# Slot pools for the residual tiles of the final gated-output stage, with the output-projection and norm stages that feed it

A Trainium2 kernel in Tile, reviewed for correctness before it was run.

## The reference

~~~python
import jax, jax.numpy as jnp
from jax import lax
import numpy as np
D_MODEL = 2048
BATCH = 1
SEQ = 1024
DEPTH = 1
D_MIX = D_MODEL
D_GMLP = D_MIX // 2
D_LRU = D_MIX - D_GMLP
CHUNK = 128
GMLP_HEAD_DIM = 128
N_GMLP_HEADS = D_GMLP // GMLP_HEAD_DIM
LRU_BLOCK = 128
N_LRU_BLOCKS = D_LRU // LRU_BLOCK
CONV_WIDTH = 4
LRU_C = 8.0
D_PLE = 256
EPS = 1e-6
D_IN_PROJ = 3 * D_GMLP + 2 * D_LRU
kernel_name = "hymba_gmlp_rglru_sandwich_ple"
def rmsnorm(x, g):
    xf = x.astype(jnp.float32)
    y = xf * lax.rsqrt(jnp.mean(xf * xf, axis=-1, keepdims=True) + EPS)
    return (y * g.astype(jnp.float32)).astype(x.dtype)
def layernorm(x, g, b):
    xf = x.astype(jnp.float32)
    mu = jnp.mean(xf, axis=-1, keepdims=True)
    xc = xf - mu
    y = xc * lax.rsqrt(jnp.mean(xc * xc, axis=-1, keepdims=True) + EPS)
    return (y * g.astype(jnp.float32) + b.astype(jnp.float32)).astype(x.dtype)
def gmlp_branch(u, v, ln_g, ln_b, w_s, b_s):
    bsz, s, _ = v.shape
    u = jax.nn.gelu(u)
    v = layernorm(jax.nn.gelu(v), ln_g, ln_b)
    vc = v.reshape(bsz, s // CHUNK, CHUNK, N_GMLP_HEADS, GMLP_HEAD_DIM)
    causal = jnp.tril(jnp.ones((CHUNK, CHUNK), dtype=bool))
    w = jnp.where(causal[None], w_s, jnp.zeros_like(w_s))
    mixed = jnp.einsum('hts,bcshd->bcthd', w, vc) + jnp.transpose(b_s)[None, None, :, :, None]
    return u * mixed.reshape(bsz, s, D_GMLP)
def _lin_rec_combine(left, right):
    a_l, b_l = left
    a_r, b_r = right
    return a_l * a_r, a_r * b_l + b_r
def rglru_branch(xb, conv_w, conv_b, w_a, b_a, w_x, b_x, lam):
    bsz, s, c = xb.shape
    xc = lax.conv_general_dilated(
        xb, conv_w, window_strides=(1,), padding=[(CONV_WIDTH - 1, 0)],
        dimension_numbers=('NWC', 'WIO', 'NWC'), feature_group_count=c) + conv_b
    xh = xc.reshape(bsz, s, N_LRU_BLOCKS, LRU_BLOCK)
    r = jax.nn.sigmoid(jnp.einsum('bshi,hij->bshj', xh, w_a) + b_a).reshape(bsz, s, c)
    i = jax.nn.sigmoid(jnp.einsum('bshi,hij->bshj', xh, w_x) + b_x).reshape(bsz, s, c)
    log_a = -LRU_C * r.astype(jnp.float32) * jax.nn.softplus(-lam.astype(jnp.float32))
    a = jnp.exp(log_a)
    mult = jnp.sqrt(-jnp.expm1(2.0 * log_a))
    is_first = (jnp.arange(s) == 0)[None, :, None]
    mult = jnp.where(is_first, jnp.ones_like(mult), mult)
    bt = mult * (i * xc).astype(jnp.float32)
    _, h = lax.associative_scan(_lin_rec_combine, (a, bt), axis=1)
    return h.astype(xb.dtype)
def setup_inputs(seed: int = 0) -> dict:
    key = jax.random.key(seed)
    ks = jax.random.split(key, 24)
    f32 = jnp.float32
    n = lambda k, shape, scale: jax.random.normal(k, shape, f32) * scale
    gain = lambda k, shape: 1.0 + 0.01 * jax.random.normal(k, shape, f32)
    x = jax.random.normal(ks[0], (BATCH, SEQ, D_MODEL), f32)
    p = jax.random.normal(ks[1], (DEPTH, BATCH, SEQ, D_PLE), f32)
    pre_g = gain(ks[2], (DEPTH, D_MODEL))
    w_in = n(ks[3], (DEPTH, D_MODEL, D_IN_PROJ), D_MODEL ** -0.5)
    gmlp_ln_g = gain(ks[4], (DEPTH, D_GMLP))
    gmlp_ln_b = n(ks[5], (DEPTH, D_GMLP), 0.01)
    gmlp_ws = n(ks[6], (DEPTH, N_GMLP_HEADS, CHUNK, CHUNK), CHUNK ** -0.5)
    gmlp_bs = gain(ks[7], (DEPTH, N_GMLP_HEADS, CHUNK))
    conv_w = n(ks[8], (DEPTH, CONV_WIDTH, 1, D_LRU), CONV_WIDTH ** -0.5)
    conv_b = n(ks[9], (DEPTH, D_LRU), 0.01)
    w_a = n(ks[10], (DEPTH, N_LRU_BLOCKS, LRU_BLOCK, LRU_BLOCK), LRU_BLOCK ** -0.5)
    b_a = n(ks[11], (DEPTH, N_LRU_BLOCKS, LRU_BLOCK), 0.01)
    w_x = n(ks[12], (DEPTH, N_LRU_BLOCKS, LRU_BLOCK, LRU_BLOCK), LRU_BLOCK ** -0.5)
    b_x = n(ks[13], (DEPTH, N_LRU_BLOCKS, LRU_BLOCK), 0.01)
    a0 = jax.random.uniform(ks[14], (DEPTH, D_LRU), f32, 0.9, 0.999)
    s0 = a0 ** (1.0 / LRU_C)
    lam = jnp.log(s0) - jnp.log1p(-s0)
    gmlp_out_g = gain(ks[15], (DEPTH, D_GMLP))
    lru_out_g = gain(ks[16], (DEPTH, D_LRU))
    w_out = n(ks[17], (DEPTH, D_MIX, D_MODEL), D_MIX ** -0.5)
    post_g = gain(ks[18], (DEPTH, D_MODEL))
    w_pe = n(ks[19], (DEPTH, D_PLE, D_MODEL), D_PLE ** -0.5)
    w_pg = n(ks[20], (DEPTH, D_MODEL, D_MODEL), D_MODEL ** -0.5)
    return {"x": x, "p": p, "pre_g": pre_g, "w_in": w_in, "gmlp_ln_g": gmlp_ln_g,
            "gmlp_ln_b": gmlp_ln_b, "gmlp_ws": gmlp_ws, "gmlp_bs": gmlp_bs,
            "conv_w": conv_w, "conv_b": conv_b, "w_a": w_a, "b_a": b_a, "w_x": w_x,
            "b_x": b_x, "lam": lam, "gmlp_out_g": gmlp_out_g, "lru_out_g": lru_out_g,
            "w_out": w_out, "post_g": post_g, "w_pe": w_pe, "w_pg": w_pg}
def reference(x, p, pre_g, w_in, gmlp_ln_g, gmlp_ln_b, gmlp_ws, gmlp_bs, conv_w, conv_b,
              w_a, b_a, w_x, b_x, lam, gmlp_out_g, lru_out_g, w_out, post_g, w_pe, w_pg):
    h = x
    splits = [D_GMLP, 2 * D_GMLP, 3 * D_GMLP, 3 * D_GMLP + D_LRU]
    for l in range(DEPTH):
        hn = rmsnorm(h, pre_g[l])
        z = hn @ w_in[l]
        u, v, gate_a, xb, gate_b = jnp.split(z, splits, axis=-1)
        ya = gmlp_branch(u, v, gmlp_ln_g[l], gmlp_ln_b[l], gmlp_ws[l], gmlp_bs[l]) * jax.nn.silu(gate_a)
        yb = rglru_branch(xb, conv_w[l], conv_b[l], w_a[l], b_a[l], w_x[l], b_x[l], lam[l]) * jax.nn.silu(gate_b)
        y = jnp.concatenate([rmsnorm(ya, gmlp_out_g[l]), rmsnorm(yb, lru_out_g[l])], axis=-1)
        h = h + rmsnorm(y @ w_out[l], post_g[l])
        h = h + (p[l] @ w_pe[l]) * jax.nn.sigmoid(h @ w_pg[l])
    return h
_first_inputs = setup_inputs
def setup_inputs(seed=0):
    import zlib
    import numpy as np
    out = dict(_first_inputs(seed))
    spreads = {}
    factors = {'pre_g': 53.273,
     'gmlp_ln_g': 200.0,
     'gmlp_ln_b': 200.0,
     'gmlp_bs': 200.0,
     'b_a': 64.0,
     'b_x': 54.028,
     'gmlp_out_g': 200.0,
     'lru_out_g': 200.0,
     'post_g': 200.0,
     'conv_b': 29.205,
     'p': 3.674,
     'w_pe': 3.685,
     'w_pg': 5.263}
    for name, (base, spread) in spreads.items():
        noise = np.random.default_rng([zlib.crc32(name.encode()), seed]).standard_normal(out[name].shape)
        drawn = base * np.exp(spread * noise) if base else spread * noise
        out[name] = __import__('jax').numpy.asarray(drawn.astype(out[name].dtype))
    for name, factor in factors.items():
        out[name] = (out[name] * factor).astype(out[name].dtype)
    return out
_narrow_inputs = setup_inputs
def setup_inputs(seed=0):
    out = dict(_narrow_inputs(seed))
    wider = {'gmlp_ln_g': 12.0,
     'gmlp_ln_b': 12.0,
     'gmlp_bs': 10.88,
     'b_a': 3.78,
     'b_x': 3.71,
     'gmlp_out_g': 8.8,
     'lru_out_g': 8.5,
     'post_g': 6.13}
    for name, times in wider.items():
        mean = out[name].mean()
        out[name] = (mean + times * (out[name] - mean)).astype(out[name].dtype)
    return out
_drawn_inputs = setup_inputs
def setup_inputs(seed=0):
    import zlib
    import numpy as np
    out = dict(_drawn_inputs(seed))
    spreads = {}
    factors = {}
    for name, (base, spread) in spreads.items():
        noise = np.random.default_rng([zlib.crc32(name.encode()), seed]).standard_normal(out[name].shape)
        drawn = base * np.exp(spread * noise) if base else spread * noise
        out[name] = __import__('jax').numpy.asarray(drawn.astype(out[name].dtype))
    for name, factor in factors.items():
        out[name] = (out[name] * factor).astype(out[name].dtype)
    return out
~~~

## The kernel before

This version deadlocked:

~~~text
DeadlockException: Deadlock detected!
Tile h_10432 (needed by I-10433, InstDMACopy from kernel.py::139) is waiting for a slot of tag 'ld' of pool 'work' (bufs=4); all of that tag's slots are held by hz_10412, hz_10415, hz_10422, hz_10425.
Tile w_hl_10793 (needed by I-10794, InstActivation from kernel.py::82) is waiting for a slot of tag 'hl' of pool 'work' (bufs=3); all of that tag's slots are held by w_hl_10550, w_hl_10648, w_hl_10729.
If the tiles on a line above must be live at the same time, raise bufs= for their tag or give some of them another tag.
  line 1001, in kernel: with tile.TileContext(nc) as tc:
~~~

Parts that the change does not touch are left out, as marked.

~~~python
from contextlib import ExitStack
import concourse.bass as bass
import concourse.tile as tile
from concourse import mybir
from concourse.masks import make_identity
from concourse._compat import with_exitstack
F32 = mybir.dt.float32
F32R = mybir.dt.float32r
AF = mybir.ActivationFunctionType
ALU = mybir.AluOpType
P = 128
T = 1024
D = 2048
TH = 512
NH = 8
NC = 4
EPS = 1e-6
N_RAW = 5
N_HL = 3
N_ACT = 32
N_LD = 4
N_H = 8
_COLS = [("pre_g", 16), ("ln_g", 8), ("ln_b", 8), ("conv_w", 32), ("conv_b", 8), ("b_a", 8),
         ("b_x", 8), ("lam", 8), ("gmlp_out_g", 8), ("lru_out_g", 8), ("post_g", 16)]
_OFF = {}
# ... lines 26 to 29 left out
NCOL = _n
TWOS = (2, 2, 2, 2)
ONES = (1,) * 8
PAIRS = ((2, 2), (2, 2))
SETS = ((2, 2), (1,), (1,), (2,))
# ... lines 35 to 37 left out
W_AHEAD = 2
A_AHEAD = 3
@with_exitstack
def block_kernel(ctx: ExitStack, tc: tile.TileContext, xq, pT, w_v, w_l1, w_l2, w_u1, w_u2, w_o1, w_o2, w_g1,
                 w_g2, w_e, wsT, w_ax, cols, bs, outq):
    nc = tc.nc
    cpool = ctx.enter_context(tc.tile_pool(name="const", bufs=1))
    pool = ctx.enter_context(tc.tile_pool(name="work", bufs=1))
    zp = ctx.enter_context(tc.tile_pool(name="zp", bufs=8, space=bass.MemoryType.PSUM))
    dpool = ctx.enter_context(tc.tile_pool(name="spill", bufs=1, space=bass.MemoryType.DRAM))
    HALF = [slice(0, TH), slice(TH, T)]
    load, store = nc.sync, nc.scalar
    def dram(name, *shape):
        return dpool.tile(list(shape), F32, name=name)
# ... lines 52 to 57 left out
    cv = cpool.tile([P, NCOL], F32, name="cv")
    ones_r = cpool.tile([P, P], F32R, name="ones_r")
    ones = ones_r.bitcast(F32)
    ident = cpool.tile([P, P], F32, name="ident")
# ... lines 62 to 64 left out
    def t_raw():
        return pool.tile([P, T], F32, tag="raw", bufs=N_RAW, name="w_raw")
    def t_act(name, dtype=F32, shape=(P, 2, TH)):
        return pool.tile(list(shape), dtype, tag="act", bufs=N_ACT, name=name)
    def t_ld(name, shape=(P, 2, TH), dtype=F32):
        return pool.tile(list(shape), dtype, tag="ld", bufs=N_LD, name=name)
    def t_h(name):
        return pool.tile([P, TH], F32, tag="h", bufs=N_H, name=name)
    def psum(name="z"):
        return zp.tile([P, TH], F32, tag="z", name=name)
# ... lines 75 to 85 left out
    def rsqrt_small(dst, src, n):
        s = cpool.tile([P, n], F32, tag=f"rs_s{n}", bufs=2, name="rs_s")
# ... lines 88 to 93 left out
    def rms_small(accs, n, dst):
# ... lines 95 to 100 left out
        v = cpool.tile([P, m], F32, tag=f"rms_v{m}", bufs=2, name="rms_v")
# ... lines 102 to 104 left out
    def spread(src, dst):
        hi = cpool.tile([P, 4], F32R, tag="sp_hi", bufs=2, name="sp_hi")
        lo = cpool.tile([P, 4], F32R, tag="sp_lo", bufs=2, name="sp_lo")
        split(hi, lo, src)
        dgs = []
        for r in (hi, lo):
            dgs.append(pool.tile([P, 4, P], F32R, tag="h", bufs=N_H, name="diag"))
# ... lines 112 to 119 left out
    def add_sq(acc, src, first, tmp=None):
        if first:
            nc.scalar.activation(out=acc, in_=src, func=AF.Square)
        else:
            tmp = t_h("sq") if tmp is None else tmp
            nc.scalar.activation(out=tmp, in_=src, func=AF.Square)
            add(acc, acc, tmp, nc.gpsimd)
    smalls = {}
    def norm(accs, n, s, j, wait):
        yield wait
        small = cpool.tile([P, 4], F32, tag="small", bufs=4, name="small")
# ... lines 131 to 133 left out
        dst = pool.tile([P, TH], F32, tag="s", bufs=4, name="s")
# ... lines 135 to 137 left out
    def load_late(out, src):
        ins = load.dma_start(out=out, in_=src)
        if marks:
            tc.add_manual_dep(ins.ins, marks[-1].ins.name,
# ... lines 142 to 167 left out
    def issue():
        n = 0
        while n < len(steps):
            for m in range(0 if n == 0 else n + W_AHEAD, n + W_AHEAD + 1):
                if m < len(steps):
                    steps[m].hl = steps[m].prep()
# ... lines 174 to 188 left out
    def weights(src, start=False):
        raw = t_raw()
        if start:
            for c in HALF:
                load.dma_start(out=raw[:, c], in_=src[:, c])
        else:
            load.dma_start(out=raw, in_=src)
        return raw
    def heads(raw, start=False):
        hl = pool.tile([P, 2, T], F32R, tag="hl", bufs=N_HL, name="w_hl")
        for c in HALF if start else (slice(0, T),):
            split(hl[:, 0, c], hl[:, 1, c], raw[:, c])
        return hl
    class Acts:
        def __init__(self, name, fetch, t_d=None, made_t=False, wide=None, apart=False):
            self.fetch, self.made, self.made_t, self.apart = fetch, {}, made_t, apart
            self.wide, self.keep_t1 = wide or t_ld, True
            self.t1_d, self.t2_d = t_d or [[dram(f"{name}t{n}_{c}", P, 2, TH) for c in range(NC)] for n in (1, 2)]
        def put(self, v, c, src):
            a = t_act("a" + v + "h", F32R), t_act("a" + v + "l", F32R)
            split(a[0], a[1], src)
            self.made[v, c] = a
        def again(self, d, c):
            t = t_ld("t")
            load_late(t, d[c])
            return t
        def make(self, v, c):
# ... lines 216 to 219 left out
            elif v in ("T1", "T2") and self.made_t:
                self.put(v, c, self.again(self.t2_d if v == "T2" else self.t1_d, c))
            elif v in ("T1", "T2"):
                x11, x12 = self.fetch(0, c), self.fetch(1, c, self.wide)
                sub(x11, x12, x11)
                x22 = self.fetch(3, c, self.wide)
                t2 = t_ld("t2")
                sub(t2, x22, x11)
                store.dma_start(out=self.t2_d[c], in_=t2)
# ... lines 229 to 232 left out
            elif v in ("T3", "22"):
# ... lines 234 to 236 left out
                if not self.apart:
                    self.put("22", c, x22)
            else:
                x21, t2 = self.fetch(2, c), self.again(self.t2_d, c)
                sub(x21, x21, t2)
# ... lines 242 to 244 left out
    class Group:
# ... lines 246 to 250 left out
        def step(self, get, v, j, prep, fresh=True, post=None):
            m = 8 // self.n
            def mm(hl):
                pss = get()
                for i in range(m):
                    kp = j * m + i
                    a = [x[:, kp % 2] for x in self.acts.made[v, kp // 2]]
                    for n, (w, x) in enumerate(((0, 0), (1, 0), (0, 1))):
                        for u, ps in enumerate(pss):
# ... lines 260 to 263 left out
                            if (i, n, u) == (0, 0, 0):
                                marks.append(ins)
            return Step(prep, mm, (lambda: [f() for f in post]) if post else None,
                        self.acts.calls(v, range(j * m // 2, (j * m + m + 1) // 2)))
        def bank(self):
# ... lines 269 to 274 left out
        def each(self, f, get, last):
            return [lambda u=u: f(u, get()[u]) for u in range(self.n)] if last else []
        def set1a(self, p2):
            tiles, end = range(self.n), self.n - 1
# ... lines 279 to 292 left out
        def set1c(self, u2):
            tiles, end = range(self.n), self.n - 1
            def prep(j):
                a11 = self.raws.pop((0, j)) if self.keep else self.raw(0, j)
                a21, a22 = self.raw(2, j), self.raw(3, j)
                add(a21, a21, a22)
                sub(a22, a21, a11)
                if self.s_d is None:
                    self.raws["s1", j] = a21
                else:
                    store.dma_start(out=self.s_d[j], in_=a21)
                return heads(a22)
            for j in tiles:
                self.step(self.pa, "T2", j, lambda j=j: prep(j), False, self.each(u2, self.pa, j == end))
        def set1d(self, u4):
            tiles, end = range(self.n), self.n - 1
            def prep(j):
                return heads(self.raws.pop(("s1", j)) if self.s_d is None else weights(self.s_d[j]))
            for j in tiles:
                self.step(self.pa, "T1", j, lambda j=j: prep(j), False, self.each(u4, self.pa, j == end))
# ... lines 313 to 346 left out
        def set2_4(self, p74, late):
            tiles, end = range(self.n), self.n - 1
            def prep(j):
# ... lines 350 to 352 left out
                if self.s_d is None:
                    self.raws["22", j] = a22
                else:
                    store.dma_start(out=self.s_d[j], in_=self.s4(j, a22))
                return heads(a22)
# ... lines 358 to 380 left out
    def set1(w, at, sets, acts, make, early_half=False):
        for sizes in sets:
# ... lines 383 to 391 left out
            if early_half and sizes is sets[-1]:
# ... lines 393 to 395 left out
                for g, f in both:
                    g.set1d(f.u4)
            else:
                for g, f in both:
                    g.set1c(f.u2)
# ... lines 401 to 422 left out
    class Last2:
        def __init__(self, d, at, n, done):
            self.d, self.at, self.n, self.done, self.t = d, at, n, done, {}
        def load(self):
            for u in range(self.n):
                t = t_act("u42")
                for i, k in enumerate(("u4", "u2")):
                    self.t[u, k] = t[:, i]
# ... lines 431 to 450 left out
    cs = cpool.tile([P, 8], F32, name="cs")
    ncs = cpool.tile([P, 8], F32, name="ncs")
    def softplus8():
        lam = cv[:, _OFF["lam"]:_OFF["lam"] + 8]
        y, z, z2, q = (cpool.tile([P, 8], F32, name=f"lam_{n}") for n in ("y", "z", "z2", "q"))
# ... lines 456 to 470 left out
    xr, rb = {}, {}
    accx = [t_act("accx") for _ in range(2)]
    order = [(i, c) for i in range(2) for c in range(NC)]
    def load_x(q, c):
        t = xr[q, c] = t_act("xr")
        if (q, c) == (0, 0):
            for e in range(2):
                load.dma_start(out=t[:, e], in_=xq[q, c][:, e])
        else:
            load.dma_start(out=t, in_=xq[q, c])
    def square_x(q, c):
        j = q % 2
        if (q, c) == (j, 0):
            nc.scalar.activation(out=accx[j], in_=xr[q, c], func=AF.Square)
        else:
            tmp = t_ld("xsq")
            nc.scalar.activation(out=tmp, in_=xr[q, c], func=AF.Square)
            add(accx[j], accx[j], tmp, nc.gpsimd)
    v_d = [dram(f"v{tb}", P, 2, TH) for tb in range(8)]
    st = cpool.tile([P, 8, 2, 6], F32, name="st")
    xs = {}
    def split_x(q, c):
        a = t_act("xsh", F32R), t_act("xsl", F32R)
        i = q // 2
        for e in range(2):
# ... lines 496 to 500 left out
    def v_pass(j, n):
# ... lines 502 to 520 left out
        def finish():
            yield 4 if n == 0 else 1
            for b in range(4):
                out(b)
# ... lines 525 to 543 left out
        return steps[-len(order):]
    def fetch_x(q, c, new=t_ld):
        t = new("xn")
        if (q, c) not in xr:
# ... lines 548 to 569 left out
    def mixing():
        yield 1
        ws = t_ld("ws", (P, NH, P))
        load_late(ws, wsT)
        for h in range(NH):
            nc.gpsimd.affine_select(out=ws[:, h], in_=ws[:, h], compare_op=ALU.is_ge, fill=0.0,
                                    base=0, pattern=[[1, P]], channel_multiplier=-1)
        mb = t_ld("mb", (P, NH, P))
        load_late(mb, bs.broadcast_to([P, NH * P]).rearrange("p (h t) -> p h t", h=NH))
        mv = cpool.tile([P, 8, 2], F32, name="mv")
        var = cpool.tile([P, 8], F32, name="var")
        rv = cpool.tile([P, 8], F32, name="rv")
# ... lines 582 to 586 left out
        for tb in range(8):
            gv.append(t_act("gv"))
            load_late(gv[tb], v_d[tb])
            nc.vector.tensor_scalar(out=gv[tb], in0=gv[tb], scalar1=mv[:, tb, 0:1],
# ... lines 591 to 621 left out
    def new_acc(name):
        acc[name] = pool.tile([P, T], F32, tag="acc", bufs=1, name=name)
    class Lru:
        def __init__(self, b):
            self.b = b
        def load(self):
            b = self.b
            if b == 0:
                new_acc("b")
            self.xb, self.g = t_act("xb"), t_act("gb")
            load_late(self.xb[:, 0], l_d[b]["c11"])
            load_late(self.xb[:, 1], l_d[b]["u4"])
            load_late(self.g[:, 0], l_d[b]["u2"])
            wg = cpool.tile([P, 2 * P], F32, tag="wg", bufs=1, name="wg")
            load_late(wg, w_ax[b])
            self.wgs = cpool.tile([P, 2, 2 * P], F32R, tag="wgs", bufs=1, name="wgs")
# ... lines 638 to 645 left out
        def rest(self):
            b, g = self.b, self.g.rearrange("p a b -> p (a b)")
            xb = self.xb.rearrange("p a b -> p (a b)")
            xc = t_act("xc", shape=(P, T))
            cw = [col("conv_w", 4 * b + j) for j in range(4)]
            nc.vector.tensor_scalar(out=xc, in0=xb, scalar1=cw[3], scalar2=col("conv_b", b),
                                    op0=ALU.mult, op1=ALU.add)
            for j in (2, 1, 0):
                n = 3 - j
                nc.vector.scalar_tensor_tensor(out=xc[:, n:], in0=xb[:, :T - n], scalar=cw[j],
                                               in1=xc[:, n:], op0=ALU.mult, op1=ALU.add)
            xch, xcl = t_act("xch", F32R, (P, T)), t_act("xcl", F32R, (P, T))
            split(xch, xcl, xc)
            yield 4
            r, i = t_act("r", shape=(P, T)), t_act("i", shape=(P, T))
            for n, (dst, bias) in enumerate(((r, "b_a"), (i, "b_x"))):
                wh, wl = self.wgs[:, 0, n * P:(n + 1) * P], self.wgs[:, 1, n * P:(n + 1) * P]
# ... lines 663 to 666 left out
                for ps, s in zip(pss, HALF):
                    nc.scalar.activation(out=dst[:, s], in_=ps, func=AF.Sigmoid, bias=col(bias, b))
            th, q = t_act("th", shape=(P, T)), t_act("q", shape=(P, T))
            nc.scalar.activation(out=th, in_=r, func=AF.Tanh, scale=cs[:, b:b + 1])
            mul(i, i, xc)
# ... lines 672 to 683 left out
            add_sq(acc["b"], q, b == 0, th)
            if b == NH - 1:
                for j, c in enumerate(HALF):
                    spawn(norm([acc["b"][:, c]], D // 2, s_b, j, 2))
    s_b, s_a, s_o = {}, {}, {}
    def put_u(h, k):
        def f(u, ps):
            t = t_h(k)
            copy(t, ps)
            store.dma_start(out=u_d[h][k], in_=t)
        return f
    for at in range(NH + 1):
        if at < NH:
            l = Lru(at)
            some = Group(w_l2[at:at + 1], 1, ax2).set2(l.p7, l.p74, l.p3)
            some[0].acts.append(l.load)
        if at > 0:
            some = Group(w_u2[at - 1:at], 1, ax2).set2(*(put_u(at - 1, k) for k in ("p7", "p74", "p3")))
    ax3 = Acts("x", fetch_x, (ax1.t1_d, ax1.t2_d), made_t=True)
    ahead(range(len(steps) - 2, len(steps)), ax3.calls("21", range(NC)))
    class LastU:
        def __init__(self, at, n):
            self.at, self.n, self.t = at, n, {}
        def load(self, j):
            for n in range(self.n):
                h = self.at + n
                if j:
                    t = t_act("p37")
                    self.t[n, 1, "u"], self.t[n, 1, "g"] = t[:, 0], t[:, 1]
                    load_late(t[:, 0], u_d[h]["p3"])
                    load_late(t[:, 1], u_d[h]["p7"])
                    self.t[n, 1, "m"] = t_h("m")
                else:
                    t = t_act("p74m")
                    self.t[n, 0, "g"], self.t[n, 0, "m"] = t[:, 0], t[:, 1]
                    load_late(t[:, 0], u_d[h]["p74"])
                load_late(self.t[n, j, "m"], m_d[h][j])
        def gated(self, n, j):
            h = self.at + n
            m, u, g = (self.t.pop((n, j, k)) for k in ("m", "u", "g"))
            nc.scalar.activation(out=u, in_=u, func=AF.Gelu_apprx_tanh)
            mul(m, m, u)
            nc.scalar.activation(out=u, in_=g, func=AF.Sigmoid)
            mul(g, g, u)
            mul(m, m, g)
            store.dma_start(out=y_d[j][h // 2][:, h % 2], in_=m)
            if (h, j) == (0, 0):
                new_acc("a")
            if self.at < NH - 4:
                add_sq(acc["a"][:, HALF[j]], m, h == 0, u)
                return
            nc.scalar.activation(out=u, in_=m, func=AF.Square)
            if h < NH - 2:
                add(acc["a"][:, HALF[j]], acc["a"][:, HALF[j]], u)
                return
            squares_a[j].append(u)
            if h == NH - 1:
                spawn(norm([acc["a"][:, HALF[j]], *squares_a[j]], D // 2, s_a, j, 1))
        def p2(self, n, ps):
            self.t[n, 0, "u"] = t_h("u0")
            copy(self.t[n, 0, "u"], ps)
        def p1(self, n, ps):
            add(self.t[n, 0, "u"], self.t[n, 0, "u"], ps)
        def u2(self, n, ps):
            g = self.t[n, 0, "g"]
            add(g, g, ps)
            self.gated(n, 0)
        def u4(self, n, ps):
            u, g = self.t[n, 1, "u"], self.t[n, 1, "g"]
            add(g, g, ps)
            add(u, u, ps)
            self.gated(n, 1)
    squares_a = {0: [], 1: []}
    lasts = []
    def last_u(at, n):
        lasts.append(LastU(at, n))
        return lasts[-1]
    first = len(steps)
    set1(w_u1, 0, PAIRS, ax3, last_u, True)
    for l, ns in zip(lasts, ((8, 10), (12, 14), (24, 28), (26, 30))):
        for j, n in enumerate(ns):
            steps[first + n].acts.append(lambda l=l, j=j: l.load(j))
    normed = set()
    def fetch_y(q, c, new=t_ld):
        t = new("y")
        if (q, c) in normed:
            load_late(t, yn_d[q][c])
            return t
        normed.add((q, c))
        load_late(t, y_d[q][c])
        i, j = q // 2, q % 2
        s = has(s_b if i else s_a, j)
        for e in range(2):
            nc.vector.scalar_tensor_tensor(out=t[:, e], in0=t[:, e],
                                           scalar=col("lru_out_g" if i else "gmlp_out_g", 2 * c + e),
                                           in1=s, op0=ALU.mult, op1=ALU.mult)
        store.dma_start(out=yn_d[q][c], in_=t)
        return t
    o_u = parts("ou", NH, ("u2", "u4"))
    started, squares = set(), {0: [], 1: []}
    def done_o(u, q, t):
        store.dma_start(out=o_d[q][u // 2][:, u % 2], in_=t)
        j = q % 2
        if u >= NH - 2 and q > 0:
            sq = t_h("sq")
            nc.scalar.activation(out=sq, in_=t, func=AF.Square)
            squares[j].append(sq)
            if len(squares[j]) == 2:
                spawn(norm([acc["o"][:, HALF[j]], *squares[j]], D, s_o, j, 1))
            return
        if not started:
            new_acc("o")
        add_sq(acc["o"][:, HALF[j]], t, j not in started)
        started.add(j)
    def plain_o(j):
        def done(i, u, ps):
            t = t_h("o")
            copy(t, ps)
            done_o(u, 2 * i + j, t)
        return done
    ay1 = Acts("y", fetch_y, wide=t_act)
    first = len(steps)
    ahead(range(first - 4, first), ay1.calls("21", range(NC)))
    Group(w_o1[0:2], 2, ay1).plain("21", "11", 1, plain_o(0))
    ahead(range(first + 4, first + 12, 2), ay1.calls("T2", range(NC)))
    set1(w_o1, 2, SETS[:-1], ay1, lambda at, n: First1(o_u, at, lambda u, t: done_o(u, 0, t)))
    ay2 = Acts("y", fetch_y, (ay1.t1_d, ay1.t2_d), apart=True)
    first = len(steps)
    ahead(range(first - 3, first - 1), ay2.calls("22", range(NC)))
    ahead(range(first - 1, first + 1), ay2.calls("12", range(NC)))
    Group(w_o1[0:2], 2, ay2).plain("22", "12", 1, plain_o(1))
    ahead(range(first + 1, first + 8), ay2.calls("T3", range(NC)) + ay2.calls("T4", range(NC)))
    for at in (2, 3):
        Last2(o_u, at, 1, done_o).run(Group(w_o2[at:at + 1], 1, ay2))
    both = [(Group(w_o2[at:at + 2], 2, ay2), Last2(o_u, at, 2, done_o)) for at in (4, 6)]
    for g, f in both:
        n = len(steps)
        g.s_d = sum_places(2)
        g.set2_7(f.p7)
        g.set2_4(f.p74, False)
        steps[n].acts.append(f.load)
    for g, f in both:
        g.set2_3(f.p3, False)
    normed_h = set()
    def fetch_h(q, c, new=t_ld):
        t = new("h")
        if (q, c) in normed_h:
            load_late(t, h_d[q][c])
            return t
        normed_h.add((q, c))
        i, j = q // 2, q % 2
        load_late(t, o_d[q][c])
        x = t_act("x2")
        load_late(x, xq[q, c])
        for e in range(2):
            nc.vector.scalar_tensor_tensor(out=t[:, e], in0=t[:, e],
                                           scalar=col("post_g", 8 * i + 2 * c + e),
                                           in1=has(s_o, j), op0=ALU.mult, op1=ALU.mult)
        add(t, t, x)
        store.dma_start(out=h_d[q][c], in_=t)
        return t
    z_u = parts("zu", NH, ("c11", "c21", "u2", "u4"))
    def put_z(u, k, t):
        store.dma_start(out=z_u[u][k], in_=t)
    def plain_z(i, u, ps):
        t = t_h("z")
        copy(t, ps)
        put_z(u, ("c11", "c21")[i], t)
    ah1 = Acts("h", fetch_h, wide=t_act)
    ah1.keep_t1 = False
    first = len(steps)
    ahead(range(first - 2, first + 4), ah1.calls("21", range(NC)) + ah1.calls("11", range(NC)))
    Group(w_g1[0:2], 2, ah1).plain("21", "11", 1, plain_z)
    steps[first].lead = 2
    ahead(range(first + 4, first + 14, 2), ah1.calls("T2", range(NC)))
    set1(w_g1, 2, SETS[:-1], ah1, lambda at, n: First1(z_u, at, lambda u, t: put_z(u, "c11", t)))
    ah2 = Acts("h", fetch_h, (ah1.t1_d, ah1.t2_d), apart=True)
    pa = []
    def make_p():
        for k in range(2):
            t = t_ld("p")
            load_late(t, pT[k].rearrange("p (j t) -> p j t", j=2))
            pa.append((t_act("pah", F32R), t_act("pal", F32R)))
            split(pa[k][0], pa[k][1], t)
    class OutZ(Last2):
        def __init__(self, at, n):
            Last2.__init__(self, z_u, at, n, lambda u, q, t: self.out(u - at, q, t))
            self.h, self.hl, self.e = {}, {}, {}
        def load_e(self):
            if not pa:
                make_p()
            for u in range(self.n):
                raw = t_raw()
                load_late(raw[:, 0:TH], w_e[self.at + u])
                self.hl[u] = t_act("we", F32R)
                split(self.hl[u][:, 0], self.hl[u][:, 1], raw[:, 0:TH])
        def load_h(self, *ks):
            for u in range(self.n):
                at = self.at + u
                for i in range(2):
                    t = t_ld("hz")
                    for j in range(2):
                        load_late(t[:, j], h_d[2 * i + j][at // 2][:, at % 2])
                        self.h[u, 2 * i + j] = t[:, j]
                for k in ks:
                    self.t[u, k] = t_h(k)
                    load_late(self.t[u, k], z_u[at][k])
        def product_e(self, q):
            i, j = q // 2, q % 2
            for u in range(self.n):
                ps = self.e[u, q] = psum("e")
                for k in range(2):
                    o = (2 * i + k) * P
                    for n, (w, x) in enumerate(((0, 0), (1, 0), (0, 1))):
                        nc.tensor.matmul(ps, lhsT=self.hl[u][:, w, o:o + P], rhs=pa[k][x][:, j],
                                         start=k == 0 and n == 0, stop=k == 1 and n == 2)
        def out(self, u, q, t, z=None):
            nc.scalar.activation(out=t, in_=t if z is None else z, func=AF.Sigmoid)
            mul(t, t, self.e.pop((u, q)))
            add(t, t, self.h.pop((u, q)))
            store.dma_start(out=outq[q, self.at + u], in_=t)
        def old(self, q, k):
            self.product_e(q)
            for u in range(self.n):
                self.out(u, q, self.t.pop((u, k)))
        def beside(self, step, f):
            mm = step.mm
            step.mm = lambda hl: (f(), mm(hl))
        def run(self, group):
            some, n = group.set2(self.p7, self.p74, self.p3), self.n
            some[0].acts.extend((self.load, self.load_e))
            some[n - 1].acts.append(lambda: self.load_h("c11"))
            for i, q in enumerate((3, 1, 2)):
                self.beside(some[(i + 1) * n - 1], lambda q=q: self.product_e(q))
            self.beside(some[n], lambda: self.old(0, "c11"))
        def plain(self, i, u, ps):
            self.out(u, 2 * i + 1, t_h("z"), ps)
    first = len(steps)
    ahead(range(first - 3, first - 1), ah2.calls("12", range(NC)))
    ahead(range(first - 1, first + 1), ah2.calls("22", range(NC)))
    z = OutZ(0, 2)
    some = Group(w_g1[0:2], 2, ah2).plain("12", "22", 0, z.plain)
    some[2].acts.append(z.load_e)
    some[3].acts.append(lambda: z.load_h("c11", "c21"))
    z.beside(some[4], lambda: z.old(0, "c11"))
    z.beside(some[5], lambda: z.product_e(1))
    z.beside(some[6], lambda: z.old(2, "c21"))
    z.beside(some[7], lambda: z.product_e(3))
    ahead(range(first + 2, first + 9), ah2.calls("T3", range(NC)) + ah2.calls("T4", range(NC)))
    for at in range(2, NH):
        OutZ(at, 1).run(Group(w_g2[at:at + 1], 1, ah2))
    issue()
def kernel(**inputs):
    import numpy as np
    import concourse.bacc as bacc
    from concourse.bass_utils import run_bass_kernel_spmd
    f = {k: np.asarray(v) for k, v in inputs.items()}
    def units(n1, n2, k1, k2, sizes):
        tiles = []
        at = 0
        for n in sizes:
            m = 8 // n
            for j in range(n):
                kq = []
                for w in (n1, n2):
                    for k in (k1, k2):
                        a = w[k + j * m * P:k + (j + 1) * m * P, at * P:(at + n) * P]
                        kq.append(a.reshape(m, P, n * P).transpose(1, 0, 2).reshape(P, T))
                tiles.append(np.stack(kq))
            at += n
        return np.stack(tiles)
    w_in = f["w_in"][0]
    w_out = f["w_out"][0]
    w_pg = f["w_pg"][0]
    u, v, ga, xb, gb = (w_in[:, 1024 * i:1024 * (i + 1)] for i in range(5))
    wv = []
    for j in range(4):
        wv.append(np.stack([v[k + 256 * j:k + 256 * (j + 1), n:n + 512].reshape(2, P, 512)
                            .transpose(1, 0, 2).reshape(P, T) for n in (0, 512) for k in (0, 1024)]))
    o_n = (w_out[:, :1024], w_out[:, 1024:], 0, 1024)
    g_n = (w_pg[:, :1024], w_pg[:, 1024:], 0, 1024)
    cols = {
        "pre_g": f["pre_g"][0].reshape(16, P).T,
        "ln_g": f["gmlp_ln_g"][0].reshape(8, P).T,
        "ln_b": f["gmlp_ln_b"][0].reshape(8, P).T,
        "conv_w": f["conv_w"][0].reshape(4, 8, P).transpose(2, 1, 0).reshape(P, 32),
        "conv_b": f["conv_b"][0].reshape(8, P).T,
        "b_a": f["b_a"][0].T,
        "b_x": f["b_x"][0].T,
        "lam": f["lam"][0].reshape(8, P).T,
        "gmlp_out_g": f["gmlp_out_g"][0].reshape(8, P).T,
        "lru_out_g": f["lru_out_g"][0].reshape(8, P).T,
        "post_g": f["post_g"][0].reshape(16, P).T,
    }
    arrays = {
        "xq": f["x"][0].T.reshape(2, 4, 2, P, 2, TH).transpose(0, 4, 1, 3, 2, 5).reshape(4, 4, P, 2, TH),
        "pT": f["p"][0, 0].T.reshape(2, P, T),
        "w_v": np.stack(wv),
        "w_l1": units(xb, gb, 0, 1024, SET1),
        "w_l2": units(xb, gb, 0, 1024, ONES),
        "w_u1": units(u, ga, 0, 1024, TWOS),
        "w_u2": units(u, ga, 0, 1024, ONES),
        "w_o1": units(*o_n, B1),
        "w_o2": units(*o_n, B2),
        "w_g1": units(*g_n, B1),
        "w_g2": units(*g_n, ONES),
        "w_e": f["w_pe"][0].reshape(2, P, 2, NH, P).transpose(3, 1, 2, 0, 4).reshape(NH, P, TH),
        "wsT": f["gmlp_ws"][0].transpose(2, 0, 1),
        "w_ax": np.concatenate([f["w_a"][0], f["w_x"][0]], axis=2),
        "cols": np.concatenate([cols[n] for n, _ in _COLS], axis=1),
        "bs": f["gmlp_bs"][0].reshape(1, NH * P),
    }
    arrays = {k: np.ascontiguousarray(v) for k, v in arrays.items()}
    nc = bacc.Bacc("TRN2", target_bir_lowering=False, num_devices=1, dynamic_dma_scratch_size=1024)
    args = [nc.dram_tensor(k, v.shape, mybir.dt.from_np(v.dtype), kind="ExternalInput").ap()
            for k, v in arrays.items()]
    args.append(nc.dram_tensor("outq", (4, NH, P, TH), F32, kind="ExternalOutput").ap())
    with tile.TileContext(nc) as tc:
        block_kernel(tc, *args)
    r = run_bass_kernel_spmd(nc, [arrays], core_ids=[0])
    out = r.results[0]["outq"].reshape(2, 2, NH, P, TH)
    return np.ascontiguousarray(out.transpose(1, 4, 0, 2, 3).reshape(T, D)).reshape(1, T, D)
~~~

## The change

The last stage adds `h` to the gated product for two units at once, so `load_h` needs four residual tiles. In the two-unit case these now come from the 32-slot `act` tag instead of the 4-slot `ld` tag, which leaves `ld` free for the activation fetches the same group still needs. The single-unit groups keep using `ld`, where they need two tiles each. Arithmetic, layout and total SBUF stay the same.

~~~diff
--- before.py
+++ after.py
@@ -880,9 +880,9 @@
         def load_h(self, *ks):
             for u in range(self.n):
                 at = self.at + u
                 for i in range(2):
-                    t = t_ld("hz")
+                    t = t_ld("hz") if self.n == 1 else t_act("hz")
                     for j in range(2):
                         load_late(t[:, j], h_d[2 * i + j][at // 2][:, at % 2])
                         self.h[u, 2 * i + j] = t[:, j]
                 for k in ks:
~~~

## The check

The check is the build for the chip, then a run in the instruction-level simulator with its race detector on. The run must end, and the outputs must be finite and agree with the reference within bounds. The ways it can end:

A. it passes
B. a data race: two accesses to the same memory (SBUF, PSUM or DRAM) that nothing orders, a PSUM bank conflict among them
C. a semaphore race: a wait that different increments can meet, or an increment or clear that is not ordered with a wait and can change what the wait sees
D. deadlock or hang: instructions wait on each other for ever, whether the build finds the cycle, the simulator stops, or the run times out
E. NaN or inf turns up in an output or on the way
F. wrong values: finite, but they differ from the reference by more than the check allows
G. a read of memory that was never written or still holds another tile's data, or an access out of bounds
H. the build refuses the kernel: no space, an operand or instruction that the hardware rules do not allow, or a check of the builder such as low-precision accumulation
I. the chip stops the program with an error

## The review, before the run

**The old cycle.** The names and ids in the message fit `z = OutZ(0, 2)`. Its `load_h("c11", "c21")` makes two `hz` tiles per unit, so four tiles fill all of `N_LD = 4`. Each `hz` holds two quadrants and is freed only after `z.plain`, around `some[5]` and `some[7]`. The next `ld` tile, `h_10432`, is a `fetch_h` written after `load_h`. It is most likely one of the last "22" chunks, which the late steps of the same group consume. That closes the cycle and also explains the stuck `hl` ring.

**Slots after the change.**
- Shape: `act` and `ld` tiles are both `(P, 2, TH)` in 4-byte types, 4 KiB per partition. No pool grows, so space is unchanged.
- `act` around `first`: "12" takes 8, "22" 8, `pah`/`pal` 4, `we` 2 and `hz` 4, which is 26 of 32. Older T1/T2 tiles drain through steps that need none of these.
- T3 (8) takes the 6 free slots, then those that "12" frees. `u42` and `we` of the next unit bring the count to 28.
- T4 (8) gets 4 slots at once. The rest come from `hz` (4) and the old `we` (2), freed by `some[7]`. No step of the two-unit group reads T3 or T4, so this waiting is not circular.
- Steady state: "22", T3, T4 and `pa` hold 28, and two generations of `u42` and `we` make exactly 32. This is tight but drains.
- `ld` in steady state: two generations of two `hz` tiles make 4. T4 needs two `ld` tiles at once beside one generation. A step's own activation calls appear to run with `A_AHEAD = 3`, so T4 is complete before the second generation loads. The issue loop is partly hidden, so some deadlock risk remains.

**Ordering.** `load_late` writes each half of `hz`, `out` reads it through `self.h.pop((u, q))`, and Tile orders the two and the slot reuse. There are no manual semaphores. The `h_d` reads follow the stores in `fetch_h`. Each half of `hz` is loaded before its read, so nothing unwritten is read.

**PSUM.** The two-unit group holds four output banks, and `product_e` adds two at a time. Each tile is one 512-column fp32 bank, which the Trainium skill's PSUM page gives as the limit for one matmul output. `product_e` starts on its first matmul and stops on its last.

**Numerics: the least trusted place is `done_o`.** The previous build stopped before any value was compared, so this code is not vouched for. The guard is `if u >= NH - 2 and q > 0:`, with `j = q % 2`. It spawns the norm when `len(squares[j]) == 2`.

Units 6 and 7 go through `Last2(o_u, 6, 2, done_o)`, which delivers q = 3, 2 and 1. `OutZ.run` confirms this set by preparing `product_e` for `(3, 1, 2)`.
- j = 0 receives only q = 2 for u = 6 and 7. That is two squares, and the norm is correct.
- j = 1 receives q = 3 and q = 1 for both units. That is four squares, but the norm is spawned at the second.

The list `[acc["o"][:, HALF[j]], *squares[j]]` is built at that call, so later entries never join it.

The visible order makes it worse. `set2_7` and `set2_4` run for both groups before any `set2_3`, and p3 supplies q = 1, because `LastU` adds p3 to the first output half of token half 1. The norm for j = 1 therefore starts after p7 of units 6 and 7, with a wait of 1. The q = 1 squares of units 6 and 7 are certainly missing: 256 of 2048 features. Those of units 4 and 5 are probably missing too, making 512.

The divisor stays `D`, so `s_o[1]` is too large by about 1/sqrt(0.875) = 1.07 to 1/sqrt(0.75) = 1.15. With `post_g` near 200, that term dominates `h`. Half the tokens would be finite but 7 to 15 percent off, far beyond what the hi/lo matmul splitting aims for. Nothing visible repairs `s_o[1]` afterwards.

**Chances.** A 19, B 1, C 1, D 17, E 1, F 58, G 1, H 1, I 1.

Forecast: F

## The result

The version gave wrong values.

~~~text
output 0 (1, 1024, 2048): relative error 1.093e-01 (under 2e-2 is asked for); farthest at (0, 741, 1187): -1146.502685546875 for -986.878662109375
~~~

## The repair

A later version passed the same check. Against the failing version:

~~~diff
--- before.py
+++ after.py
@@ -782,19 +782,19 @@
     o_u = parts("ou", NH, ("u2", "u4"))
     started, squares = set(), {0: [], 1: []}
     def done_o(u, q, t):
         store.dma_start(out=o_d[q][u // 2][:, u % 2], in_=t)
         j = q % 2
         if u >= NH - 2 and q > 0:
             sq = t_h("sq")
             nc.scalar.activation(out=sq, in_=t, func=AF.Square)
             squares[j].append(sq)
-            if len(squares[j]) == 2:
+            if len(squares[j]) == (2, 4)[j]:
                 spawn(norm([acc["o"][:, HALF[j]], *squares[j]], D, s_o, j, 1))
             return
         if not started:
             new_acc("o")
         add_sq(acc["o"][:, HALF[j]], t, j not in started)
         started.add(j)
     def plain_o(j):
         def done(i, u, ps):
             t = t_h("o")
~~~

## Why

**The fault.** `done_o` gathers the last squares of the output projection and starts the norm on a fixed count:

`if u >= NH - 2 and q > 0:` … `squares[j].append(sq)` … `if len(squares[j]) == 2:`

Here `j = q % 2` is the token half. For units 6 and 7, `j = 0` receives only q = 2, which makes two squares. `j = 1` receives q = 3 and q = 1, which makes four. The test `== 2` therefore fires for `j = 1` when half of its squares are still missing. `[acc["o"][:, HALF[j]], *squares[j]]` is built at that call. Later squares only lengthen a list whose entries nothing reads again, and the count never returns to 2.

**Order of events.** The loop over `both` issues `set2_7` and `set2_4` for units 4–5 and then for units 6–7. Only after that does `for g, f in both: g.set2_3(f.p3, False)` run. `LastU` places p7 in q = 3, p74 in q = 2 and p3 in q = 1; `Last2` presumably does the same. Under that mapping the norm for half 1 starts after p7 of units 6 and 7. It misses q = 1 of units 6 and 7, and also q = 1 of units 4 and 5, whose `add_sq` into `acc["o"]` comes later.

**Arithmetic.** Four units of 128 features are 512 of `D` = 2048. The divisor stays `D`, so `s_o[1]` is too large by about 1/sqrt(0.75) = 1.155, an error near 0.155 on half the tokens. If the tool's figure is a root-mean-square ratio over the whole output, that gives 0.1547/sqrt(2) = 0.109, against the printed 1.093e-01. Losing 256 features would give about 0.049. The farthest point is token 741, in half 1 (512–1023), and 1146.5/986.9 is 1.16.

**The repair.** Its one changed line, `if len(squares[j]) == (2, 4)[j]:`, waits for all four squares of half 1 and leaves half 0 at two. By the fourth square, units 4 and 5 have also been added, because their `set2_3` comes first. The norm then sees the full sum, so this is a cure. That version passed.

**Not involved.** The reviewed edit, `t_ld("hz") if self.n == 1 else t_act("hz")`, does not touch this arithmetic. It stopped the deadlock, since this run reached its output check. It thereby exposed a count that the deadlocked build never got far enough to test.

**Not settled.** The bodies of `Last2.p7`, `p74` and `p3` and the definition of the error figure are not printed. The split between 512 and 256 missing features therefore rests on the number matching.

## On a chip

A chip would do the same harm: `norm` would compute `s_o[1]` from an incomplete sum of squares, and half the tokens would be scaled wrongly with no error raised. This rests on the code alone; the fault is in the order and count of correctly synchronised operations.

## The review in hindsight

The review named both the letter and the line. The deciding step was to refuse to treat the earlier code as proven: "The previous build stopped before any value was compared, so this code is not vouched for." It then counted arrivals per token half, two squares for j = 0 and four for j = 1, against the single constant 2.

The upper end of its predicted range, "7 to 15 percent off" on half the tokens, fits the result: about 15.5 percent on half the tokens is 0.109 over the whole output, if the figure is a root-mean-square ratio. The case it called only probable, with units 4 and 5 also missing, is the one the printed figure favours. The visible order of `set2_7`, `set2_4` and `set2_3` pointed to it, though the `Last2` bodies that would settle it are not printed.

Its 17 for D reflected an issue loop that is partly hidden. The run showed that the slot counts did drain.

## What to carry to other kernels

When a reduction starts on a count of contributions, count the arrivals separately for each key; one constant is wrong as soon as the keys receive different numbers. Check also that everything added to the shared accumulator is issued before the step that trips the count. When a change clears a deadlock, review the values of the whole kernel, because the stopped build never compared any.
